# A change to a kernel

A Trainium2 kernel in Tile. Each change is traced through the code before it is run; then its result is given, and at the end why.

## The inputs

From the reference program:

~~~python
D_MODEL = 1024
BATCH = 1
SEQ = 128
DEPTH = 2
DEC_BATCH = 1
DEC_SEQ = 1024
PAST_LEN = 128
GRID_W = 64
EPS = 1e-6
ROPE_BASE = 10000.0
BLOCK = 128
NEG_INF = -1e30
D_RNN = 1024
RNN_BLOCKS = 8
RNN_BW = D_RNN // RNN_BLOCKS
CONV_W = 4
CONV_LEFT = (CONV_W - 1) // 2
LRU_C = 8.0
MLA_HEADS = 8
MLA_NOPE = 64
MLA_ROPE = 32
MLA_V = 64
Q_LORA = 384
KV_LORA = 256
MLA_WIDTH = MLA_HEADS * MLA_V
SWA_HEADS = 8
SWA_KV_HEADS = 2
SWA_GROUPS = SWA_HEADS // SWA_KV_HEADS
SWA_HD = 64
WINDOW = 128
SWA_WIDTH = SWA_HEADS * SWA_HD
N_BRANCH = 3
D_IN = (2 * D_RNN + Q_LORA + KV_LORA + MLA_ROPE + MLA_WIDTH
        + SWA_HEADS * SWA_HD + 2 * SWA_KV_HEADS * SWA_HD + SWA_WIDTH + N_BRANCH * D_MODEL)
kernel_name = "hybrid_flow_backbone_step"
~~~

The reference program's inputs, by name, type and shape:

~~~text
x_prompt: float32 [1, 128, 1024]
x_sample: float32 [1, 1024, 1024]
cache_mla_ckv: float32 [1, 2, 128, 256]
cache_mla_krope: float32 [1, 2, 128, 32]
cache_swa_k: float32 [1, 2, 128, 2, 64]
cache_swa_v: float32 [1, 2, 128, 2, 64]
state_rglru: float32 [1, 2, 2, 1024]
c: float32 [1, 1024]
c_ctx: float32 [1024]
w_mod: float32 [2, 1024, 3072]
b_mod: float32 [2, 3072]
g_norm: float32 [2, 1024]
w_in: float32 [2, 1024, 7584]
conv_w: float32 [2, 4, 1024]
conv_b: float32 [2, 1024]
lru_wa: float32 [2, 2, 8, 128, 128]
lru_ba: float32 [2, 2, 1024]
lru_wi: float32 [2, 2, 8, 128, 128]
lru_bi: float32 [2, 2, 1024]
lru_lam: float32 [2, 2, 1024]
mla_q_norm: float32 [2, 384]
mla_w_uq: float32 [2, 384, 768]
mla_kv_norm: float32 [2, 256]
mla_w_ukv: float32 [2, 256, 1024]
swa_sink: float32 [2, 8]
w_br_rnn: float32 [2, 1024, 1024]
w_br_mla: float32 [2, 512, 1024]
w_br_swa: float32 [2, 512, 1024]
w_out: float32 [2, 1024, 1024]
final_norm: float32 [1024]
~~~

## The kernel

This version passes the check below. Parts that the changes do not touch are left out, as marked.

~~~python
from contextlib import ExitStack
import numpy as np
import concourse.bass as bass
import concourse.tile as tile
from concourse import mybir
from concourse.masks import make_identity
F32 = mybir.dt.float32
F32R = mybir.dt.float32r
ACT = mybir.ActivationFunctionType
ALU = mybir.AluOpType
AX = mybir.AxisListType
PSUM = bass.MemoryType.PSUM
DRAM = bass.MemoryType.DRAM
P = 128
D = 1024
KT = 8
T = 1152
NL = 1024
NT = 9
CH = 384
NCH = 3
# ... lines 22 to 28 left out
RF = (0,) * 5 + (2,) + (1,) * 11 + (6,)
# ... lines 30 to 35 left out
def _backbone(ctx, tc, nc, a, depth):
    def pool(name, bufs=1, side="left", space=None, stack=ctx):
        kw = {} if space is None else {"space": space}
        if space is None:
            kw["side"] = side
        return stack.enter_context(tc.tile_pool(name=name, bufs=bufs, reuse_waits="tile", **kw))
    base = pool("base")
    wp = pool("wp", bufs=2)
    dr = pool("dr", space=DRAM)
    psd = pool("psd", bufs=2, space=PSUM)
    def f(x):
        return x.bitcast(F32)
    def split(hi, lo, src, hi_eng="act", lo_eng="dve"):
        if hi_eng == "act":
            nc.scalar.copy(out=hi, in_=src)
        elif hi_eng == "dve":
            nc.vector.tensor_copy(out=hi, in_=src)
        else:
            nc.gpsimd.tensor_copy(out=hi, in_=src)
        eng = nc.vector if lo_eng == "dve" else nc.gpsimd
        eng.tensor_tensor(out=lo, in0=src, in1=f(hi), op=ALU.subtract)
    def wload(src, nk, n, nm, lo_eng="pool", fp=None):
        raw = wp.tile([P, 8, P], F32, tag="wr", name=f"wr_{nm}")
        wq, t = (wp, "w") if fp is None else (fp, "f")
        hi = wq.tile([P, 8, P], F32R, tag=t + "h", name=f"wh_{nm}")
        lo = wq.tile([P, 8, P], F32R, tag=t + "l", name=f"wl_{nm}")
        def view(t):
            return t.rearrange("p k n -> p (k n)")[:, 0:nk * n].rearrange("p (k n) -> p k n", k=nk)
        raw, hi, lo = view(raw), view(hi), view(lo)
        nc.sync.dma_start(out=raw, in_=src)
        split(hi, lo, raw, "act", lo_eng)
        return hi, lo
    def mm3(ps, terms):
        n = 0
        last = 3 * len(terms) - 1
        for (ah, al), (bh, bl) in terms:
            for x, y in ((ah, bh), (ah, bl), (al, bh)):
                nc.tensor.matmul(ps, x, y, start=n == 0, stop=n == last)
                n += 1
    ident = base.tile([P, P], F32, name="ident")
    make_identity(nc, ident)
    ident_r = base.tile([P, P], F32R, name="ident_r")
    nc.vector.tensor_copy(out=ident_r, in_=ident)
    ones = base.tile([P, P], F32, name="ones")
    nc.vector.memset(ones, 1.0)
    eps_t = base.tile([P, 1], F32, name="eps_t")
    nc.vector.memset(eps_t, EPS)
    tiny_t = base.tile([P, 1], F32, name="tiny_t")
    nc.vector.memset(tiny_t, float(2.0 ** -100))
    mhalf = base.tile([P, 1], F32, name="mhalf")
    nc.vector.memset(mhalf, -0.5)
    e_t = base.tile([P, 16], F32, name="e_t")
# ... lines 88 to 90 left out
    mask = base.tile([P, 2, P], F32R, name="mask")
    nc.vector.tensor_copy(out=mask, in_=mask_f)
    fn = base.tile([P, 8], F32, name="fn")
    nc.sync.dma_start(out=fn, in_=a["fnorm"])
    rg = base.tile([P, depth, 2, 8], F32, name="rg")
    cond = base.tile([P, 8, 2], F32, name="cond")
    nc.sync.dma_start(out=cond, in_=a["cond"])
# ... lines 98 to 118 stand in the diff
                    st["ps"] = psd.tile([P, 512], F32, tag="d", name=f"mod{l}_{c}")
# ... lines 120 to 125 stand in the diff
                    return
                mr = base.tile([4, 512], F32, tag="mr", name=f"mr{l}_{c}", bufs=1)
                nc.scalar.copy(out=mr, in_=ps[0:4, :])
                ps = psd.tile([P, 512], F32, tag="d", name=f"modT{l}_{c}")
                for i in range(4):
                    nc.tensor.transpose(ps[:, 4 * i:4 * i + 4], mr[:, i * P:(i + 1) * P], ident[0:4, 0:4])
                mo = base.tile([P, 4, 4], F32, tag="mo", name=f"mo{l}_{c}", bufs=2)
                nc.vector.tensor_copy(out=mo, in_=ps[:, 0:16].rearrange("p (a b) -> p a b", b=4))
                nc.vector.tensor_tensor(
                    out=mo[:, :, 0:2], in0=mo[:, :, 0:2],
                    in1=sv[:, V_BMOD + 4 * c:V_BMOD + 4 * c + 4].unsqueeze(2).to_broadcast([P, 4, 2]), op=ALU.add)
                nc.vector.tensor_tensor(out=mod[:, 4 * c:4 * c + 4], in0=mo[:, :, 0:2], in1=mo[:, :, 2:4], op=ALU.add)
                if c == 3:
                    nc.vector.scalar_tensor_tensor(
                        out=ga, in0=mod[:, 8:16, :], scalar=1.0,
                        in1=sv[:, V_G:V_G + 8].unsqueeze(2).to_broadcast([P, 8, 2]), op0=ALU.add, op1=ALU.mult)
            return setup, [piece]
        def decay():
            lam = sv[:, V_LAM:V_LAM + 16]
            na = base.tile([P, 16], F32, tag="sp", name=f"na{l}", bufs=6)
            nc.vector.scalar_tensor_tensor(out=na, in0=lam, scalar=-1.0, in1=lam, op0=ALU.mult, op1=ALU.min)
            ex = base.tile([P, 16], F32, tag="sp", name=f"ex{l}", bufs=6)
            nc.gpsimd.tensor_tensor(out=ex, in0=e_t, in1=na, op=ALU.pow)
            den = base.tile([P, 16], F32, tag="sp", name=f"den{l}", bufs=6)
            nc.vector.tensor_scalar(out=den, in0=ex, scalar1=2.0, scalar2=None, op0=ALU.add)
            nc.vector.reciprocal(out=den, in_=den)
            s = base.tile([P, 16], F32, tag="sp", name=f"s{l}", bufs=6)
            nc.vector.tensor_tensor(out=s, in0=ex, in1=den, op=ALU.mult)
            s2 = base.tile([P, 16], F32, tag="sp", name=f"s2{l}", bufs=6)
            nc.vector.tensor_tensor(out=s2, in0=s, in1=s, op=ALU.mult)
            acc = base.tile([P, 16], F32, tag="sp", name=f"acc{l}", bufs=6)
            nc.vector.memset(acc, 1.0 / 17.0)
            for n in (15, 13, 11, 9, 7, 5, 3, 1):
                nc.vector.tensor_tensor(out=acc, in0=acc, in1=s2, op=ALU.mult)
                nc.vector.tensor_scalar(out=acc, in0=acc, scalar1=1.0 / n, scalar2=None, op0=ALU.add)
            nc.vector.tensor_tensor(out=acc, in0=acc, in1=s, op=ALU.mult)
            ng = base.tile([P, 16], F32, tag="sp", name=f"ng{l}", bufs=6)
# ... lines 163 to 169 stand in the diff
            nxt = None
            for j, pc in enumerate(pieces):
                if j == 0 and i + 1 < len(units):
                    nxt = units[i + 1][0]()
                pc(w)
                yield
            w = nxt
    def segs(c):
        if c < 2:
            return ((0, CH, 0),)
        return ((0, NL - 2 * CH, 0), (NL - 2 * CH, CH, 1))
    def rstd_of(sp, pp, ptag, xt, nm):
        acc = sp.tile([P, CH], F32, tag="ssa", name=f"ssa{nm}")
        for k in range(KT):
            if k == 0:
                nc.scalar.activation(out=acc, in_=xt[:, 0], func=ACT.Square)
                continue
            sq = sp.tile([P, CH], F32, tag="sq", name=f"sq{nm}_{k}", bufs=2)
            nc.scalar.activation(out=sq, in_=xt[:, k], func=ACT.Square)
            nc.vector.tensor_tensor(out=acc, in0=acc, in1=sq, op=ALU.add)
        ps = pp.tile([P, 512], F32, tag=ptag, name=f"ss{nm}")
        r3 = sp.tile([P, 3], F32, tag="r3", name=f"r3{nm}", bufs=2)
        for i in range(3):
            nc.tensor.matmul(ps[:, i:i + 1], acc[:, i * P:(i + 1) * P], ones[:, 0:1], start=True, stop=True)
        nc.vector.tensor_scalar(out=r3, in0=ps[:, 0:3], scalar1=1.0 / D, scalar2=EPS, op0=ALU.mult, op1=ALU.add)
        nc.gpsimd.tensor_tensor(out=r3, in0=r3, in1=mhalf.to_broadcast([P, 3]), op=ALU.pow)
        dg = sp.tile([P, 3, P], F32, tag="dg", name=f"dg{nm}")
        for i in range(3):
            nc.vector.tensor_scalar(out=dg[:, i], in0=ident, scalar1=r3[:, i:i + 1], scalar2=None, op0=ALU.mult)
        ps = pp.tile([P, 512], F32, tag=ptag, name=f"rb{nm}")
        for i in range(3):
            nc.tensor.matmul(ps[:, i * P:(i + 1) * P], ones, dg[:, i], start=True, stop=True)
# ... lines 202 to 231 stand in the diff
        yr_d = [dr.tile([P, T], F32, name=f"yr{l}_{m}") for m in range(8)]
        gm_d = [dr.tile([P, T], F32, name=f"gm{l}_{m}") for m in range(4)]
        gs_d = dr.tile([P, 4, T], F32, name=f"gs{l}")
        sg_d = [dr.tile([P, T], F32, name=f"sg{l}_{m}") for m in range(24)]
        u_d = [dr.tile([P, T], F32, name=f"u{l}_{m}") for m in range(8)]
# ... lines 237 to 241 left out
        ym_d = [dr.tile([P, T], F32, name=f"ym{l}_{m}") for m in range(4)]
        ys_d = dr.tile([P, 4, T], F32, name=f"ys{l}")
        def hchunk(k, c):
            return H[c][0][:, k], H[c][1][:, k]
        def htok(k, t):
            c, o = t // 3, (t % 3) * P
            return H[c][0][:, k, o:o + P], H[c][1][:, k, o:o + P]
        def in_unit(tag, m, evac, fp=None):
            def setup():
                return wload(a["w_fm"][l, m], KT, P, f"in{l}_{m}", fp=fp)
            def piece(c, w):
                wh, wl = w
                ps = psr.tile([P, 512], F32, tag=tag, name=f"in{l}_{m}_{c}")
                mm3(ps[:, 0:CH], [((wh[:, k], wl[:, k]), hchunk(k, c)) for k in range(KT)])
                evac(c, ps[:, 0:CH])
            return setup, [lambda w, c=c: piece(c, w) for c in range(NCH)]
        with ExitStack() as rst:
            rp = pool(f"rnn{l}", stack=rst)
            tp = pool(f"tm{l}", stack=rst)
            fp = pool(f"fw{l}", bufs=2, stack=rst)
            ep = pool(f"ev{l}", bufs=2, stack=rst)
            psr = pool(f"psr{l}", bufs=3, space=PSUM, stack=rst)
# ... lines 264 to 272 left out
            def rnn_units(ft):
# ... lines 274 to 298 left out
                def gate(d, g, c, w):
# ... lines 300 to 309 left out
                    nc.scalar.activation(out=dst[:, c0:c1], in_=ps[:, 0:c1 - c0], func=ACT.Sigmoid,
                                         bias=sv[:, vb + 8 * d + ft:vb + 8 * d + ft + 1])
# ... lines 312 to 315 left out
                def scan():
# ... lines 317 to 331 left out
                    for d in range(2):
                        nc.vector.tensor_tensor(out=ii[d], in0=ii[d], in1=tt[d], op=ALU.mult)
                        for s0, s1, ctxp in ((0, NL, False), (CTX, CTX + P, True)):
# ... lines 335 to 337 left out
                            init = 0.0 if ctxp else sv[:, V_H0 + 8 * d + ft:V_H0 + 8 * d + ft + 1]
# ... lines 339 to 348 left out
            def tm_unit(gi, evac):
                off, n = TM[gi]
                def setup():
                    wh = tp.tile([P, KT, 384], F32R, tag="twh", name=f"twh{l}_{gi}")
                    wl = tp.tile([P, KT, 384], F32R, tag="twl", name=f"twl{l}_{gi}")
                    for q in range(4):
                        raw = wp.tile([P, 8, P], F32, tag="wr", name=f"twr{l}_{gi}_{q}")
                        raw = raw.rearrange("p a b -> p (a b)")[:, 0:2 * n].rearrange("p (k n) -> p k n", k=2)
                        nc.sync.dma_start(out=raw, in_=a["w_tm"][l, :, 2 * q:2 * q + 2, off:off + n])
                        split(wh[:, 2 * q:2 * q + 2, 0:n], wl[:, 2 * q:2 * q + 2, 0:n], raw, "act", "pool")
                    return wh, wl
                def piece(t, w):
                    wh, wl = w
                    ps = psr.tile([P, 512], F32, tag="b", name=f"tm{l}_{gi}_{t}")
                    mm3(ps[:, 0:n], [(htok(k, t), (wh[:, k, 0:n], wl[:, k, 0:n])) for k in range(KT)])
                    evac(t, ps[:, 0:n])
# ... lines 365 to 385 left out
            def rope_rows(ps, nb, t, ct, st, out, nm):
                b3 = ps.rearrange("p (b e) -> p b e", e=64)
                o3 = out.rearrange("p (b e) -> p b e", e=64)
                tmp = ep.tile([P, 256], F32, tag="rt", name=f"rt{nm}")
# ... lines 390 to 392 left out
                for j in range(4):
                    i = j ^ 1
                    sbc = rope[:, t, st, 16 * j:16 * j + 16].unsqueeze(1).to_broadcast([P, nb, 16])
                    nc.vector.tensor_tensor(out=o3[:, :, 16 * j:16 * j + 16], in0=b3[:, :, 16 * i:16 * i + 16],
                                            in1=sbc, op=ALU.mult)
                nc.gpsimd.tensor_tensor(out=out, in0=out, in1=tmp[:, 0:nb * 64], op=ALU.add)
            def ev_qs(half):
                def go(t, ps):
# ... lines 401 to 404 left out
                    else:
                        nc.scalar.activation(out=o[:, 0:256], in_=ps, func=ACT.Copy, scale=0.125)
# ... lines 407 to 424 left out
                return go
            def ev_sig(dst):
                def go(c, ps):
                    o = ep.tile([P, 384], F32, tag="eo", name="osg")
                    nc.scalar.activation(out=o, in_=ps, func=ACT.Sigmoid)
# ... lines 430 to 438 stand in the diff
                if i < 4:
                    fill.append(in_unit("b", 16 + i, ev_silu(gm_d[i]), fp))
# ... lines 441 to 454 stand in the diff
                for _ in R:
                    pass
        hst.close()
        def merge(pp, tag, sp, name, nk, wsrc, ys, br, first, whole, store):
            def unit(m):
                r = {}
                def setup():
                    return wload(wsrc[m], nk, P, f"{name}{l}_{m}")
                def load(tag, src, c):
                    if not whole:
                        t = sp.tile([P, CH], F32, tag=tag, name=f"{tag}{name}{l}_{m}_{c}")
                        nc.sync.dma_start(out=t, in_=src[:, c * CH:(c + 1) * CH])
                        return t
                    if c == 0:
                        r[tag] = sp.tile([P, T], F32, tag=tag, name=f"{tag}{name}{l}_{m}", bufs=2)
                        nc.sync.dma_start(out=r[tag], in_=src)
                    return r[tag][:, c * CH:(c + 1) * CH]
                def piece(c, w):
                    wh, wl = w
                    cs = slice(c * CH, (c + 1) * CH)
                    sg = load("msg", sg_d[8 * br + m], c)
                    uo = None if first else load("muo", u_d[m], c)
                    ps = pp.tile([P, 512], F32, tag=tag, name=f"mg{name}{l}_{m}_{c}")
                    mm3(ps[:, 0:CH], [((wh[:, k], wl[:, k]), (ys[k][0][:, cs], ys[k][1][:, cs])) for k in range(nk)])
                    nc.vector.tensor_tensor(out=sg, in0=ps[:, 0:CH], in1=sg, op=ALU.mult)
                    if not first:
                        nc.gpsimd.tensor_tensor(out=sg, in0=sg, in1=uo, op=ALU.add)
                    if store is not None:
                        store(m, c, cs, sg)
                    elif not whole:
                        nc.sync.dma_start(out=u_d[m][:, cs], in_=sg)
                    elif c == NCH - 1:
                        nc.sync.dma_start(out=u_d[m], in_=r["msg"])
                return setup, [lambda w, c=c: piece(c, w) for c in range(NCH)]
            return stream([unit(m) for m in range(8)])
        with ExitStack() as ast:
            mp = pool(f"mla{l}", side="right", stack=ast)
            mst = ExitStack()
            yp = pool(f"yrp{l}", stack=mst)
            sp = pool(f"yrs{l}", bufs=3, stack=mst)
            ps6 = pool(f"ps6{l}", bufs=4, space=PSUM, stack=mst)
            ys = []
            for k in range(8):
                raw = sp.tile([P, T], F32, tag="yraw", name=f"yraw{l}_{k}", bufs=2)
                nc.sync.dma_start(out=raw, in_=yr_d[k])
                yh = yp.tile([P, T], F32R, tag=f"yh{k}", name=f"yh{l}_{k}")
                yl = yp.tile([P, T], F32R, tag=f"yl{k}", name=f"yl{l}_{k}")
# ... lines 502 to 552 left out
            KK = []
            for d in range(3):
                KK.append((mp.tile([P, 1280], F32R, name=f"kh{l}_{d}"), mp.tile([P, 1280], F32R, name=f"kl{l}_{d}")))
            for g0 in range(0, 10, 2):
# ... lines 557 to 559 left out
                cs = slice(g0 * P, (g0 + 2) * P)
                for d in range(3):
                    rs = slice(64, 128) if d == 0 else slice(0, 64)
# ... lines 563 to 576 left out
            st = {}
            def gen_k(p):
                wh, wl = wload(a["w_uk"][l, p], 2, P, f"uk{l}_{p}")
                def piece(c0, c1):
                    ps = psd.tile([P, 512], F32, tag="d", name=f"k{l}_{p}_{c0}")
                    n = c1 - c0
                    mm3(ps[:, 0:n], [((wh[:, k], wl[:, k]), (ckh[:, k, c0:c1], ckl[:, k, c0:c1])) for k in range(2)])
                    for d in range(2):
                        rs = slice(64 * d, 64 * d + 64)
                        kh, kl = kk_of(2 * p + d)
                        nc.scalar.copy(out=kh[rs, c0:c1], in_=ps[rs, 0:n])
                        nc.vector.tensor_tensor(out=kl[rs, c0:c1], in0=ps[rs, 0:n], in1=f(kh[rs, c0:c1]), op=ALU.subtract)
                return [lambda c=c: piece(*c) for c in ((0, 512), (512, 1024), (1024, 1280))]
            def gen_q(h):
                wh, wl = wload(a["w_uq"][l, h], 3, P, f"uq{l}_{h}")
# ... lines 592 to 594 left out
                def piece(c):
                    cs = slice(c * CH, (c + 1) * CH)
                    ps = psd.tile([P, 512], F32, tag="d", name=f"q{l}_{h}_{c}")
                    mm3(ps[:, 0:CH], [((wh[:, k], wl[:, k]), (cqh[:, k, cs], cql[:, k, cs])) for k in range(3)])
                    qf = mq.tile([P, CH], F32, tag="qf", name=f"qf{l}_{h}_{c}")
                    nc.vector.tensor_tensor(out=qf, in0=ps[:, 0:CH], in1=tab[:, h % 2, cs], op=ALU.mult)
                    split(qh[:, cs], ql[:, cs], qf, "act", "pool")
                return [lambda c=c: piece(c) for c in range(NCH)]
            def gen_v(g):
                wh, wl = wload(a["w_uv"][l, g], 2, 256, f"uv{l}_{g}")
                st["V", g] = {}
                def piece(t):
                    ps = psd.tile([P, 512], F32, tag="d", name=f"v{l}_{g}_{t}")
                    cs = slice(t * P, (t + 1) * P)
                    mm3(ps[:, 0:256], [((ckh[:, k, cs], ckl[:, k, cs]), (wh[:, k], wl[:, k])) for k in range(2)])
                    v = mq.tile([P, 4, P], F32R, tag="v", name=f"v{l}_{g}_{t}", bufs=11)
                    p4 = ps[:, 0:256].rearrange("p (h e) -> p h e", e=64)
                    for d in range(2):
                        ho = 64 * d
                        nc.scalar.copy(out=v[:, d::2, ho:ho + 64], in_=p4[:, d::2, :])
                    for d in range(2):
                        ho, lo = 64 * d, 64 * (1 - d)
                        nc.vector.tensor_tensor(out=v[:, d::2, lo:lo + 64], in0=p4[:, d::2, :],
                                                in1=f(v[:, d::2, ho:ho + 64]), op=ALU.subtract)
                    st["V", g][t] = v
                return [lambda t=t: piece(t) for t in range(10)]
            def soft_pieces(u):
# ... lines 622 to 624 left out
                if pr == 3:
                    pts.append(mq.tile([P, P], F32, tag="pc", name=f"pc{l}_{h}"))
# ... lines 627 to 634 left out
                def finish(i, Ss, first):
                    mx = mxs[i]
                    m = mx[:, 0:1]
                    if len(Ss) == 2:
                        m = mx[:, 2:3]
                        nc.vector.tensor_tensor(out=m, in0=mx[:, 0:1], in1=mx[:, 1:2], op=ALU.min)
                    for e in (range(len(Ss)) if first == 0 else (1, 0)):
                        S, k0 = Ss[e]
                        nc.scalar.activation(out=pts[i][:, k0:k0 + S.shape[-1]], in_=S, func=ACT.Exp, bias=m,
                                             accum_out=mx[:, 3 + e:4 + e])
                    if len(Ss) == 2:
                        nc.vector.tensor_tensor(out=mx[:, 3:4], in0=mx[:, 3:4], in1=mx[:, 4:5], op=ALU.add)
                    nc.vector.reciprocal(out=mx[:, 5:6], in_=mx[:, 3:4])
                    nc.gpsimd.tensor_scalar(out=pts[i], in0=pts[i], scalar1=mx[:, 5:6], scalar2=1.0, op0=ALU.mult, op1=ALU.mult)
# ... lines 649 to 672 left out
            def attend_pieces(u):
# ... lines 674 to 677 left out
                nm = f"{l}_{h}_{pr}"
                cs = slice(pr * 256, pr * 256 + n)
                d = h % 2
                rs, ro = slice(64 * d, 64 * d + 64), slice(64 - 64 * d, 128 - 64 * d)
# ... lines 682 to 698 left out
                def pv(j):
# ... lines 700 to 702 left out
                    for i, k in enumerate((2 * j, 2 * j + 1)):
                        if k < 9:
                            for e, x in enumerate(parts[j]):
# ... lines 706 to 709 left out
                    if pr == 3:
                        for e, x in enumerate(parts[j]):
                            nc.tensor.matmul(O[:, 256:384], V[9][:, h % 4, :], x[:, 256:384], start=e == 0, stop=e == 1)
                    tmp = mq.tile([P, CH], F32, tag="ot", name=f"ot{nm}", bufs=1)
                    gt = mq.tile([P, CH], F32, tag="gt", name=f"gt{nm}")
                    nc.sync.dma_start(out=gt[rs, 0:n], in_=gm_d[h // 2][rs, cs])
                    nc.scalar.copy(out=tmp[rs, 0:n], in_=O[ro, 0:n])
                    yt = mq.tile([P, CH], F32, tag="y", name=f"y{nm}", bufs=1)
                    nc.vector.tensor_tensor(out=yt[rs, 0:n], in0=O[rs, 0:n], in1=tmp[rs, 0:n], op=ALU.add)
                    nc.gpsimd.tensor_tensor(out=yt[rs, 0:n], in0=yt[rs, 0:n], in1=gt[rs, 0:n], op=ALU.mult)
                    nc.sync.dma_start(out=ym_d[h // 2][rs, cs], in_=yt[rs, 0:n])
                return [lambda j=j: tr(j) for j in range(5)], [lambda j=j: pv(j) for j in range(5)]
            units = [(h, pr) for h in range(8) for pr in range(4)]
            with tc.manual_schedule(engines={mybir.EngineType.PE}):
# ... lines 724 to 728 left out
                for i, u in enumerate(units):
# ... lines 730 to 742 left out
                    if W or i + 1 == len(units):
                        order += tail + W[6:]
                        tail = []
                    for pc in order:
                        pc()
# ... lines 748 to 753 stand in the diff
            KH = [swp.tile([P, 1280], F32R, name=f"skh{l}_{g}") for g in range(2)]
            KL = [swp.tile([P, 1280], F32R, name=f"skl{l}_{g}") for g in range(2)]
            VV = swp.tile([P, 10, 2, P], F32R, name=f"sv{l}")
            snk = swp.tile([P, 8], F32, name=f"snk{l}")
            qt, soft = {}, {}
            def kv_src(t):
                if t == 8:
                    return a["c_k"][l], a["c_v"][l]
# ... lines 762 to 779 stand in the diff
                for g in range(2):
                    nc.scalar.copy(out=VV[:, :, g, 64 * g:64 * g + 64], in_=vr[:, :, 64 * g:64 * g + 64])
                for g in range(2):
                    nc.vector.tensor_tensor(out=VV[:, :, g, 64 - 64 * g:128 - 64 * g], in0=vr[:, :, 64 * g:64 * g + 64],
                                            in1=f(VV[:, :, g, 64 * g:64 * g + 64]), op=ALU.subtract)
            def k_prep(t0):
                kk = qt.pop(("k", t0))
                ps = psd.tile([P, 512], F32, tag="d", name=f"skt{l}_{t0}")
                for g in range(2):
                    for i in range(2):
                        o = (2 * g + i) * P
                        nc.tensor.transpose(ps[:, o:o + P], kk[:, i, g].rearrange("p a e -> p (a e)"), ident)
                cs = slice(t0 * P, (t0 + 2) * P)
                for g in range(2):
                    nc.scalar.copy(out=KH[g][:, cs], in_=ps[:, 256 * g:256 * g + 256])
                for g in range(2):
                    nc.vector.tensor_tensor(out=KL[g][0:64, cs], in0=ps[0:64, 256 * g:256 * g + 256], in1=f(KH[g][0:64, cs]),
# ... lines 797 to 803 stand in the diff
                nc.scalar.copy(out=q, in_=ps)
                nc.vector.tensor_tensor(out=q[64:128], in0=ps[64:128], in1=f(q[64:128]), op=ALU.subtract)
                qt[t, g] = q
            def blocks_of(n):
                return [b for b in (n - 1, n, n + 1) if 0 <= b < 8] + [8] if n < 8 else [9]
            def s_soft(n, g):
                blocks = blocks_of(n)
                w = len(blocks) * P
                mx = sq.tile([P, 4, 4], F32, tag="mx", name=f"smx{l}_{n}_{g}", bufs=4)
# ... lines 813 to 815 left out
                for i, b in enumerate(blocks):
                    if runs and runs[-1][1] + runs[-1][2] == b:
                        runs[-1][2] += 1
                    else:
                        runs.append([i, b, 1])
                def head(j):
                    h = 4 * g + j
                    S = psw.tile([P, 512], F32, tag="s", name=f"ss{l}_{n}_{h}", bufs=3)
                    q = qt[n, g][:, j * P:(j + 1) * P]
                    for i, b, cnt in runs:
                        o = S[:, i * P:(i + cnt) * P]
                        ks = slice(b * P, (b + cnt) * P)
# ... lines 828 to 831 left out
                        for z, (ii, bb) in enumerate(msk):
# ... lines 833 to 837 left out
                    pt = sq.tile([P, 512], F32, tag="pt", name=f"spt{l}_{n}_{h}", bufs=12)
                    nc.scalar.activation(out=pt[:, 0:w], in_=S[:, 0:w], func=ACT.Exp, bias=mx[:, 0, j:j + 1],
                                         accum_out=mx[:, 1, j:j + 1])
                    pts.append(pt)
                    if j == 3:
                        nc.vector.tensor_tensor(out=mx[:, 2], in0=snk[:, 4 * g:4 * g + 4], in1=mx[:, 0], op=ALU.add)
                        nc.scalar.activation(out=mx[:, 2], in_=mx[:, 2], func=ACT.Exp)
                        nc.vector.tensor_tensor(out=mx[:, 1], in0=mx[:, 1], in1=mx[:, 2], op=ALU.add)
# ... lines 846 to 850 left out
            def s_attend(n, g):
# ... lines 852 to 869 left out
                def pv(i):
# ... lines 871 to 878 left out
                    rs, ro = slice(64 * g, 64 * g + 64), slice(64 - 64 * g, 128 - 64 * g)
# ... lines 880 to 892 left out
            for k in range(4):
                raw = sp.tile([P, T], F32, tag="yraw", name=f"ymraw{l}_{k}", bufs=1)
                nc.sync.dma_start(out=raw, in_=ym_d[k])
                yh = ymp.tile([P, T], F32R, name=f"ymh{l}_{k}")
                yl = ymp.tile([P, T], F32R, name=f"yml{l}_{k}")
                split(yh, yl, raw, "act", "pool" if k % 2 else "dve")
                ym.append((yh, yl))
            M = merge(psw, "m", sp, "mla", 4, a["w_br_mla"][l], ym, 1, False, True, None)
# ... lines 901 to 904 left out
            with tc.manual_schedule(engines={mybir.EngineType.PE}):
# ... lines 906 to 925 left out
                for i, (n, g) in enumerate(su):
# ... lines 927 to 930 left out
                        q_load(su[i + 4][0])
                    m1 = [lambda: mg(1)]
                    m2 = [lambda i=i: mg(2 if i >= 12 else 1 if i % 4 == 0 else 0)]
                    order = (Tp[0:1] + S[0:1] + Tp[1:2] + S[1:2] + Vp[0:1] + Tp[2:3] + m1 + Vp[1:2] + S[2:3] +
                             Tp[3:4] + Vp[2:3] + Qp + S[3:4] + m2 + Vp[3:])
# ... lines 936 to 992 stand in the diff
        H = H2
        L = Ln
    nc.sync.dma_start(out=a["o_rg"], in_=rg)
def _tables():
    def tables(rot):
# ... lines 998 to 1008 left out
    cs, ss = tables(64)
    s = np.float32(96.0 ** -0.5)
    nope = np.full((64, T), s, np.float32)
    co = np.full((32, T), s, np.float32)
    si = np.zeros((32, T), np.float32)
    co[:, :NL] = cm.T * s
    si[:, :NL] = sm.T * s
    ev = np.concatenate([nope, co, si])
    od = np.concatenate([co, si, nope])
    qtab = np.ascontiguousarray(np.stack([ev, od], axis=1))
    rope_k = np.stack([cm.reshape(8, P, 32), sm.reshape(8, P, 32)], axis=2).transpose(1, 0, 2, 3)
    rope_s = np.stack([cs.reshape(8, P, 64), ss.reshape(8, P, 64)], axis=2).transpose(1, 0, 2, 3)
# ... lines 1021 to 1023 left out
    mask = np.stack([lowm, upm], axis=1)
    c = np.ascontiguousarray
    return {"qtab": c(qtab), "rope_k": c(rope_k), "rope_s": c(rope_s), "mask": c(mask)}
def _layout(i):
# ... lines 1028 to 1030 left out
    out = {"x": c(x.T.reshape(KT, P, T).transpose(1, 0, 2))}
# ... lines 1032 to 1035 left out
    wm = i["w_mod"].reshape(dep, 4, 2, P, 6, 512)
    out["w_mod"] = c(wm.transpose(0, 4, 1, 3, 2, 5))
    def mt(w):
        lead, kk, n = w.shape[:-2], w.shape[-2] // P, w.shape[-1] // P
# ... lines 1040 to 1064 left out
    sv = np.zeros((dep, P, V_N), np.float32)
# ... lines 1066 to 1104 left out
~~~

## The check

Each version is built for the chip and then run in the instruction-level simulator with its race detector on. The run must end, and the outputs must be finite and agree with the reference within bounds. A version can fail by a data race, a semaphore race, a deadlock, NaN or inf, wrong values, a read of memory that it has not written, or a refusal by the build. The simulator fills memory that was never written with NaN and refuses most reads of bytes that still belong to an earlier tile. Tile gives a tile its slot at its first write; tiles of one tag take their slots in the order in which the code first writes them, while other ready work may be reordered; a deadlock over slots is found when the kernel is built.

## Change 1, to the kernel above

~~~diff
--- before.py
+++ after.py
@@ -98,21 +98,28 @@
     sc = base.tile([P, 8, 2], F32, name="sc")
     nc.scalar.activation(out=sc, in_=cond, func=ACT.Sigmoid)
     nc.vector.tensor_tensor(out=sc, in0=sc, in1=cond, op=ALU.mult)
+    scf = base.tile([P, 8, 4], F32, name="scf")
+    nc.vector.memset(scf, 0.0)
+    nc.vector.tensor_copy(out=scf[:, :, 0:2], in_=sc)
     sc4 = base.tile([P, 8, 4], F32R, name="sc4")
     nc.vector.tensor_copy(out=sc4[:, :, 0:2], in_=sc)
     nc.vector.tensor_tensor(out=sc4[:, :, 2:4], in0=sc, in1=f(sc4[:, :, 0:2]), op=ALU.subtract)
-    def prepare(l, fp=None):
+    def prepare(l, fp):
         sv = base.tile([P, V_N], F32, tag="sv", name=f"sv{l}", bufs=2)
         nc.sync.dma_start(out=sv, in_=a["sv"][l])
         mod = base.tile([P, 24, 2], F32, tag="mod", name=f"mod{l}", bufs=2)
         ga = base.tile([P, 8, 2], F32, tag="ga", name=f"ga{l}", bufs=2)
         s4 = base.tile([P, 16], F32, tag="s4", name=f"s4{l}", bufs=2)
         m8 = base.tile([P, 16], F32, tag="m8", name=f"m8{l}", bufs=2)
-        st = {}
+        st = {"fp": fp}
         def unit(c, q):
+            direct = l == 0 and c < 4
             def setup():
-                st["w"] = wload(a["w_mod"][l, c, q], 2, 512, f"wm{l}_{c}_{q}", "dve" if fp is None and q % 2 else "pool", fp)
-                return st["w"]
+                if direct:
+                    w = fp.tile([P, 2, 512], F32, tag="wm", name=f"wm{c}_{q}", bufs=6)
+                    nc.sync.dma_start(out=w, in_=a["w_mod"][l, c, q])
+                    return w, None
+                return wload(a["w_mod"][l, c, q], 2, 512, f"wm{l}_{c}_{q}", fp=st["fp"])
             def piece(w):
                 wh, wl = w
                 if q == 0:
@@ -120,6 +127,9 @@
                 ps = st["ps"]
                 for k in range(2):
                     kk = 2 * q + k
+                    if direct:
+                        nc.tensor.matmul(ps[0:4, :], scf[:, kk, :], wh[:, k, :], start=kk == 0, stop=kk == 7)
+                        continue
                     nc.tensor.matmul(ps[0:4, :], sc4[:, kk, :], wh[:, k, :], start=kk == 0, stop=False)
                     nc.tensor.matmul(ps[0:4, :], sc4[:, kk, :], wl[:, k, :], start=False, stop=kk == 7)
                 if q < 3:
@@ -163,7 +173,7 @@
             nc.vector.tensor_scalar(out=ng, in0=lam, scalar1=-4.0, scalar2=0.0, op0=ALU.mult, op1=ALU.max)
             nc.vector.scalar_tensor_tensor(out=s4, in0=acc, scalar=8.0, in1=ng, op0=ALU.mult, op1=ALU.add)
             nc.vector.tensor_scalar(out=m8, in0=s4, scalar1=-2.0, scalar2=None, op0=ALU.mult)
-        return {"sv": sv, "mod": mod, "ga": ga, "s4": s4, "m8": m8}, [unit(c, q) for c in range(6) for q in range(4)], decay
+        return {"sv": sv, "mod": mod, "ga": ga, "s4": s4, "m8": m8, "st": st}, [unit(c, q) for c in range(6) for q in range(4)], decay
     def stream(units):
         w = units[0][0]()
         for i, (_, pieces) in enumerate(units):
@@ -202,30 +212,47 @@
         rs = sp.tile([P, CH], F32, tag="rs", name=f"rs{nm}")
         nc.scalar.copy(out=rs, in_=ps[:, 0:CH])
         return rs
-    def make_h(sp, pp, ptag, hp, xt, c, L, nm):
-        rs = rstd_of(sp, pp, ptag, xt, nm)
+    def make_h(sp, hp, xt, rs, c, L, nm):
         hh = hp.tile([P, KT, CH], F32R, tag=f"h{c}", name=f"hh{nm}")
         hl = hp.tile([P, KT, CH], F32R, tag=f"l{c}", name=f"hl{nm}")
         for k in range(KT):
-            ht = sp.tile([P, CH], F32, tag="ht", name=f"ht{nm}_{k}", bufs=2)
-            nc.vector.tensor_tensor(out=ht, in0=xt[:, k], in1=rs, op=ALU.mult)
+            if rs is None:
+                ht = xt[:, k]
+            else:
+                ht = sp.tile([P, CH], F32, tag="ht", name=f"ht{nm}_{k}", bufs=3)
+                nc.vector.tensor_tensor(out=ht, in0=xt[:, k], in1=rs, op=ALU.mult)
             for s0, s1, w in segs(c):
-                nc.scalar.activation(out=ht[:, s0:s1], in_=ht[:, s0:s1], func=ACT.Identity,
-                                     scale=L["ga"][:, k, w:w + 1], bias=L["mod"][:, k, w:w + 1])
-            split(hh[:, k], hl[:, k], ht, "act", "dve")
+                sc, sh = L["ga"][:, k, w:w + 1], L["mod"][:, k, w:w + 1]
+                nc.scalar.activation(out=hh[:, k, s0:s1], in_=ht[:, s0:s1], func=ACT.Identity, scale=sc, bias=sh)
+                nc.gpsimd.tensor_scalar(out=ht[:, s0:s1], in0=ht[:, s0:s1], scalar1=sc, scalar2=sh,
+                                        op0=ALU.mult, op1=ALU.add)
+            nc.vector.tensor_tensor(out=hl[:, k], in0=ht, in1=f(hh[:, k]), op=ALU.subtract)
         return hh, hl
-    L, mod_units, decay = prepare(0)
-    for setup, pieces in mod_units:
-        pieces[0](setup())
-    decay()
     hst = ExitStack()
     hp = pool("hp0", side="right", stack=hst)
     H = []
-    with tc.tile_pool(name="init", bufs=2, reuse_waits="tile") as sp:
+    with ExitStack() as ist:
+        sp = pool("init", bufs=2, stack=ist)
+        psi = pool("psi", bufs=2, space=PSUM, stack=ist)
+        xts = [sp.tile([P, KT, CH], F32, tag="xt", name=f"xt{c}", bufs=3) for c in range(NCH)]
+        def load_x(c):
+            nc.sync.dma_start(out=xts[c], in_=a["x"][:, :, c * CH:(c + 1) * CH])
+        def norm_x(c):
+            rs = rstd_of(sp, psi, "i", xts[c], f"i{c}")
+            for k in range(KT):
+                nc.vector.tensor_tensor(out=xts[c][:, k], in0=xts[c][:, k], in1=rs, op=ALU.mult)
+        load_x(0)
+        L, mod_units, decay = prepare(0, sp)
+        for i, (setup, pieces) in enumerate(mod_units[:16]):
+            pieces[0](setup())
+            if i in (4, 10):
+                load_x(1 if i == 4 else 2)
         for c in range(NCH):
-            xt = sp.tile([P, KT, CH], F32, tag="xt", name=f"xt{c}")
-            nc.sync.dma_start(out=xt, in_=a["x"][:, :, c * CH:(c + 1) * CH])
-            H.append(make_h(sp, psd, "d", hp, xt, c, L, f"i{c}"))
+            norm_x(c)
+        for c in range(NCH):
+            H.append(make_h(sp, hp, xts[c], None, c, L, f"i{c}"))
+        decay()
+        mod_units = mod_units[16:]
     for l in range(depth):
         sv = L["sv"]
         xsrc = a["x"] if l == 0 else xdr
@@ -430,9 +457,11 @@
                     nc.sync.dma_start(out=dst[:, c * CH:(c + 1) * CH], in_=o)
                 return go
             tms = (ev_cq, ev_ck, ev_qs(0), ev_qs(1), ev_kv)
-            Ln, mod_units, decay = prepare(l + 1, fp) if l + 1 < depth else (None, [], None)
+            L["st"]["fp"] = fp
+            Ln, more, decay = prepare(l + 1, fp) if l + 1 < depth else (None, [], None)
             if decay:
                 decay()
+            mod_units = mod_units + more
             fill = []
             for i in range(5):
                 fill.append(tm_unit(i, tms[i]))
@@ -441,14 +470,14 @@
                     fill.append(in_unit("b", 20 + i, ev_silu(gs_d[:, i]), fp))
             for m in range(24):
                 fill.append(in_unit("b", 24 + m, ev_sig(sg_d[m]), fp))
-                fill += mod_units[m:m + 1]
+                fill += mod_units[m:m + 1] + mod_units[24 + m:25 + m]
             F = stream(fill)
             R = stream([u for ft in range(8) for u in rnn_units(ft)])
             with tc.manual_schedule(engines={mybir.EngineType.PE}):
                 for ft in range(8):
                     for i in range(18):
                         next(R)
-                        for _ in range(RF[i]):
+                        for _ in range(5 if l and ft == 0 and i == 1 else RF[i]):
                             next(F, None)
                 for _ in F:
                     pass
@@ -748,6 +777,7 @@
         with ExitStack() as sst:
             ymp = pool(f"ymp{l}", side="right", stack=sst)
             sp = pool(f"mgs{l}", bufs=2, side="right", stack=sst)
+            sqa = pool(f"swaa{l}", bufs=2, stack=sst)
             swp = pool(f"swa{l}", stack=sst)
             sq = pool(f"swaq{l}", bufs=2, stack=sst)
             psw = pool(f"psw{l}", bufs=2, space=PSUM, stack=sst)
@@ -762,18 +792,18 @@
                 s = kv_d[min(t, 8)]
                 return s[:, 0:P], s[:, P:2 * P]
             def q_load(t):
-                qr = sq.tile([P, 8, 2, 64], F32, tag="qr", name=f"qr{l}_{t}")
+                qr = sqa.tile([P, 8, 2, 64], F32, tag="qr", name=f"qr{l}_{t}")
                 for i in range(2):
                     nc.sync.dma_start(out=qr[:, :, i, :], in_=qs_d[t].rearrange("p (h e) -> p h e", e=64))
                 qt["raw", t] = qr
             def k_load(t0):
-                kk = sq.tile([P, 2, 2, 2, 64], F32, tag="kk", name=f"kk{l}_{t0}")
+                kk = sqa.tile([P, 2, 2, 2, 64], F32, tag="kk", name=f"kk{l}_{t0}")
                 for t in (t0, t0 + 1):
                     for i in range(2):
                         nc.sync.dma_start(out=kk[:, t - t0, :, i, :], in_=kv_src(t)[0].rearrange("p (g e) -> p g e", g=2))
                 qt["k", t0] = kk
             def v_load():
-                vr = sq.tile([P, 10, P], F32, tag="vr", name=f"vr{l}", bufs=1)
+                vr = sqa.tile([P, 10, P], F32, tag="vr", name=f"vr{l}", bufs=1)
                 nc.sync.dma_start(out=vr[:, 0:8], in_=kv_d[0:8].rearrange("t p e -> p t e")[:, :, P:2 * P])
                 for t in (8, 9):
                     nc.sync.dma_start(out=vr[:, t], in_=kv_src(t)[1])
@@ -797,7 +827,7 @@
                                             op=ALU.subtract)
             def q_prep(t, g):
                 qr = qt["raw", t]
-                q = sq.tile([P, 512], F32R, tag="qt", name=f"qt{l}_{t}_{g}", bufs=5)
+                q = sqa.tile([P, 512], F32R, tag="qt", name=f"qt{l}_{t}_{g}", bufs=5)
                 ps = psd.tile([P, 512], F32, tag="d", name=f"sqt{l}_{t}_{g}")
                 for i in range(4):
                     nc.tensor.transpose(ps[:, i * P:(i + 1) * P], qr[:, 4 * g + i].rearrange("p a e -> p (a e)"), ident)
@@ -936,57 +966,82 @@
                     for pc in order:
                         pc()
                 mg(24)
+        mod_units = []
         fst = ExitStack()
         hst = ExitStack()
         hp = pool(f"hp{l + 1}", side="right", stack=hst)
         UH = [hp.tile([P, KT, CH], F32R, tag=f"h{c}", name=f"uh{l}_{c}") for c in range(NCH)]
         UL = [hp.tile([P, KT, CH], F32R, tag=f"l{c}", name=f"ul{l}_{c}") for c in range(NCH)]
         ps6 = pool(f"psf{l}", bufs=6, space=PSUM, stack=fst)
-        with ExitStack() as wst:
-            ysp = pool(f"ysp{l}", stack=wst)
-            sp = pool(f"sws{l}", bufs=3, stack=wst)
-            ysw = []
-            for k in range(4):
-                raw = sp.tile([P, T], F32, tag="yraw", name=f"ysraw{l}_{k}", bufs=2)
-                nc.sync.dma_start(out=raw, in_=ys_d[:, k, :])
-                yh = ysp.tile([P, T], F32R, name=f"ysh{l}_{k}")
-                yl = ysp.tile([P, T], F32R, name=f"ysl{l}_{k}")
-                split(yh, yl, raw, "act", "pool")
-                ysw.append((yh, yl))
-            def keep_u(m, c, cs, sg):
-                split(UH[c][:, m], UL[c][:, m], sg, "act", "dve")
-            for _ in merge(ps6, "f", sp, "swa", 4, a["w_br_swa"][l], ysw, 2, False, True, keep_u):
-                pass
+        ysp = pool(f"ysp{l}", bufs=2, stack=fst)
+        sp = pool(f"sws{l}", bufs=3, stack=fst)
+        fp = pool(f"fp{l}", stack=fst)
         last = l + 1 == depth
         if not last:
             xdr = dr.tile([P, KT, T], F32, name=f"x{l + 1}")
-        fp = pool(f"fp{l}", stack=fst)
         H2 = [None] * NCH
-        for chunks in ((0, 1), (2,)):
-            xn = {c: fp.tile([P, KT, CH], F32, tag="xn", name=f"xn{l}_{c}", bufs=2) for c in chunks}
-            for m in range(KT):
-                wh, wl = wload(a["w_out"][l, m], KT, P, f"wo{l}_{m}_{chunks[0]}")
-                for c in chunks:
-                    cs = slice(c * CH, (c + 1) * CH)
-                    xo = fp.tile([P, CH], F32, tag="xo", name=f"xo{l}_{m}_{c}", bufs=3)
-                    nc.sync.dma_start(out=xo, in_=xsrc[:, m, cs])
-                    ps = ps6.tile([P, 512], F32, tag="f", name=f"wo{l}_{m}_{c}")
-                    mm3(ps[:, 0:CH], [((wh[:, k], wl[:, k]), (UH[c][:, k], UL[c][:, k])) for k in range(KT)])
-                    for s0, s1, w in segs(c):
-                        nc.vector.scalar_tensor_tensor(out=xn[c][:, m, s0:s1], in0=ps[:, s0:s1],
-                                                       scalar=L["mod"][:, 16 + m, w:w + 1], in1=xo[:, s0:s1],
-                                                       op0=ALU.mult, op1=ALU.add)
-                    if not last:
-                        nc.sync.dma_start(out=xdr[:, m, cs], in_=xn[c][:, m])
-            for c in chunks:
+        xn = [None] * NCH
+        ysw = [None] * NCH
+        def load_y(c):
+            raw = ysp.tile([P, 4, CH], F32, tag="yr", name=f"ysraw{l}_{c}", bufs=1)
+            nc.sync.dma_start(out=raw, in_=ys_d[:, :, c * CH:(c + 1) * CH])
+            yh = ysp.tile([P, 4, CH], F32R, tag="yh", name=f"ysh{l}_{c}")
+            yl = ysp.tile([P, 4, CH], F32R, tag="yl", name=f"ysl{l}_{c}")
+            split(yh, yl, raw, "act", "dve")
+            ysw[c] = yh, yl
+        def swa_unit(m, c):
+            cs = slice(c * CH, (c + 1) * CH)
+            def setup():
+                return wload(a["w_br_swa"][l, m], 4, P, f"swa{l}_{m}_{c}")
+            def piece(w):
+                sg = sp.tile([P, CH], F32, tag="msg", name=f"msgs{l}_{m}_{c}")
+                nc.sync.dma_start(out=sg, in_=sg_d[16 + m][:, cs])
+                uo = sp.tile([P, CH], F32, tag="muo", name=f"muos{l}_{m}_{c}")
+                nc.sync.dma_start(out=uo, in_=u_d[m][:, cs])
+                ps = ps6.tile([P, 512], F32, tag="f", name=f"mgs{l}_{m}_{c}")
+                yh, yl = ysw[c]
+                mm3(ps[:, 0:CH], [((w[0][:, k], w[1][:, k]), (yh[:, k], yl[:, k])) for k in range(4)])
+                nc.vector.tensor_tensor(out=sg, in0=ps[:, 0:CH], in1=sg, op=ALU.mult)
+                nc.gpsimd.tensor_tensor(out=sg, in0=sg, in1=uo, op=ALU.add)
+                split(UH[c][:, m], UL[c][:, m], sg, "act", "dve")
+            return setup, [piece]
+        def out_unit(m, chunks):
+            def setup():
+                return wload(a["w_out"][l, m], KT, P, f"wo{l}_{m}_{chunks[0]}")
+            def piece(c, w):
+                cs = slice(c * CH, (c + 1) * CH)
+                if m == 0:
+                    xn[c] = fp.tile([P, KT, CH], F32, tag="xn", name=f"xn{l}_{c}", bufs=2)
+                xo = fp.tile([P, CH], F32, tag="xo", name=f"xo{l}_{m}_{c}", bufs=3)
+                nc.sync.dma_start(out=xo, in_=xsrc[:, m, cs])
+                ps = ps6.tile([P, 512], F32, tag="f", name=f"wo{l}_{m}_{c}")
+                mm3(ps[:, 0:CH], [((w[0][:, k], w[1][:, k]), (UH[c][:, k], UL[c][:, k])) for k in range(KT)])
+                for s0, s1, w_ in segs(c):
+                    nc.vector.scalar_tensor_tensor(out=xn[c][:, m, s0:s1], in0=ps[:, s0:s1],
+                                                   scalar=L["mod"][:, 16 + m, w_:w_ + 1], in1=xo[:, s0:s1],
+                                                   op0=ALU.mult, op1=ALU.add)
                 if not last:
-                    H2[c] = make_h(fp, ps6, "f", hp, xn[c], c, Ln, f"h{l}_{c}")
-                else:
-                    rs = rstd_of(fp, ps6, "f", xn[c], f"y{c}")
-                    for k in range(KT):
-                        nc.vector.scalar_tensor_tensor(out=xn[c][:, k], in0=xn[c][:, k], scalar=fn[:, k:k + 1], in1=rs,
-                                                       op0=ALU.mult, op1=ALU.mult)
-                        nc.sync.dma_start(out=a["o_y"][:, k, c * CH:(c + 1) * CH], in_=xn[c][:, k])
+                    nc.sync.dma_start(out=xdr[:, m, cs], in_=xn[c][:, m])
+            return setup, [lambda w, c=c: piece(c, w) for c in chunks]
+        def finish(c):
+            rs = rstd_of(fp, ps6, "f", xn[c], f"y{l}_{c}")
+            if not last:
+                H2[c] = make_h(fp, hp, xn[c], rs, c, Ln, f"h{l}_{c}")
+                return
+            for k in range(KT):
+                nc.vector.scalar_tensor_tensor(out=xn[c][:, k], in0=xn[c][:, k], scalar=fn[:, k:k + 1], in1=rs,
+                                               op0=ALU.mult, op1=ALU.mult)
+                nc.sync.dma_start(out=a["o_y"][:, k, c * CH:(c + 1) * CH], in_=xn[c][:, k])
+        load_y(0)
+        load_y(1)
+        for _ in stream([swa_unit(m, c) for c in range(2) for m in range(8)] + [out_unit(m, (0, 1)) for m in range(8)]):
+            pass
+        load_y(2)
+        finish(0)
+        finish(1)
+        for _ in stream([swa_unit(m, 2) for m in range(8)] + [out_unit(m, (2,)) for m in range(8)]):
+            pass
+        finish(2)
         fst.close()
         if last:
             hst.close()
~~~

### Trace

**Step 1. The hunks in order.**
- `scf` [P,8,4] F32 is added in `base`, memset to 0, with columns 0:2 copied from `sc`.
- `prepare(l, fp)` gains `st = {"fp": fp}` and a `direct` path for l=0, c<4: tag `wm`, 6 slots, F32 weights, one matmul per k instead of two.
- `prepare` also returns `"st"`.
- `make_h` takes `rs`. ACT writes `hh`, Pool rewrites `ht` in place, and DVE writes `hl`.
- The init block opens `init` and `psi` (2 banks), uses three `xt` slots, runs 16 mod units, and leaves `mod_units[16:]`.
- The fill stream takes `mod_units[m]` and `mod_units[24+m]`. Layer 1 makes five F calls at ft 0, i=1.
- The SWA tags `qr`, `kk`, `vr`, `qt` move to the new pool `sqa`.
- The tail gets per-chunk `load_y`, `swa_unit`, `out_unit` and `finish`, with `ps6`, `ysp`, `sp` and `fp` held in `fst`.

**Step 2. The direct modulation.** `w = fp.tile([P, 2, 512]...)` is filled from `a["w_mod"][l, c, q]`. `_layout` transposes (dep,4,2,P,6,512) by (0,4,1,3,2,5) to (dep,6,4,P,2,512), so the slice is [P,2,512] and the shapes agree. The matmul has `scf[:, kk, :]` as [128,4] and `wh[:, k, :]` as [128,512], both F32, into rows 0:4 of one bank. `start=kk == 0` and `stop=kk == 7` cover q=0..3 once. `continue` skips `wl`, which is None. Later, `mo[:, :, 0:2] + mo[:, :, 2:4]` reads rows 2 and 3. Are they defined? `nc.vector.memset(scf, 0.0)` makes those columns zero, so the products there are zero and the sum is right.

**Step 3. Init order.** `xts` only names tiles; first writes come in the order load_x(0), then 1 after unit 4, then 2 after unit 10. Three slots serve three tiles. Units 0..15 are c=0..3, so `ga` is made at c==3 from `mod[:, 8:16]`, which c=2 and 3 wrote. `norm_x` uses `ssa`, `sq`, `r3`, `dg`, `rs` and two `psi` banks; each `ss` tile is read by DVE before the next tile needs its slot. `make_h` follows with ga and mod columns 0:8 present. `decay()` precedes the layer loop, so `s4` and `m8` exist. PSUM use is psd 2 plus psi 2. Init SBUF is about 36 KiB of `xt`, 24 KiB of `wm` and some 12 KiB of scratch, beside 72 KiB in `hp0`; this is less than the tail added up in Step 9.

**Step 4. The new make_h.** For each segment ACT writes `hh[:, k, s0:s1]` from `ht`, then Pool executes `tensor_scalar` in place with [P,1] operands `sc` and `sh`. Could Pool overwrite before ACT reads? Both name the same tile, and Tile orders that write after read. All Pool operands are in SBUF, which the GPSIMD page requires, since Pool has no PSUM access. For c=2 the segments are 0:256 and 256:384, covering 384 before `hl[:, k]` is formed. ACT and Pool may round differently, but `hl = ht - f(hh)` absorbs the difference, so the pair represents `ht`. With `rs is None`, `ht` is a slice of `xts[c]`, not read again.

**Step 5. Remaining mod units.** At l=0, `mod_units` has 8 left plus 24, so 32. m=0 appends index 0 (layer 0, c4 q0) and index 24 (layer 1, c4 q0). m=7 appends 7 and 31. m=8..23 append 8..23, which are layer 1 c0..c3. All 32 appear once. Layer 1 thus does c4, c5 first; `ga` at its c==3 still follows c=2 and 3. Each layer owns its `st`, so `st["ps"]` cannot be mixed. `L["st"]["fp"] = fp` gives layer 0's late setups the live pool. At the layer end `mod_units = []`, so layer 1 sees an empty list, and its L, which is `Ln`, carries `"st"`.

**Step 6. Do two open groups exhaust psd?** At m=0, mod0 c4 takes slot 0 and mod1 c4 slot 1 of tag `d`; both stay open until m=3. At m=3, mod0 finishes, `mr` copies it out, and modT0 needs a slot: mod0's is free after that copy. Then mod1 finishes, copies, and modT1 takes the slot that this releases or the other one. m=4 repeats with c=5. No request there depends on later PE work. Separate banks keep the `start` flags apart; the PSUM page limits clearing to one bank. A third user of `d` between m=0 and m=3 would be stuck. The fill units there are `in_unit("b", ...)`, from `psr`. The tile line of `gate` is left out; `psr` with three buffers over two tags would take exactly the other six banks, but the gate's tag is not visible. This stays an open risk.

**Step 7. Five early F calls in layer 1.** Unit 1 is `in_unit("b", 16)`, whose weights take slots of `fp`; the next `twh` belongs to unit 3, set up at piece 12, after unit 0's ninth piece, so later R loads through `wr` do not wait behind it. The new counts are pieces 0..4 at i=1, 5 and 6 at i=5, 7 at i=6, and 8 at i=7. Other waits of R's loads are not excluded, and R's units are left out.

**Step 8. SWA pool move.** Each printed tile under `qr`, `kk`, `vr` and `qt` changes pool with the same counts, default 2, `vr` 1, `qt` 5. Total bytes are unchanged, and `sqa` closes with `sst`.

**Step 9. Tail space.** Per partition: ysp 6144 + 4×6144 = 30720; sws 6×1536 = 9216; fp has xn 24576, xo 4608, ht 4608, sq 3072, and ssa, dg, rs 4608, about 41500. With hp 73728 and wp 24576 the sum is about 179700 bytes. The printed part of `base` is a few KiB, against about 208 KiB usable. PSUM is 6 + 2 banks.

**Step 10. Tail dependences.** `load_y(0)` and `load_y(1)` fill both `yh` slots; `load_y(2)` comes after all units that read chunk 0. `xn` has two slots; chunk 2's first write follows `finish(0)` in code, whose reads release slot 0. `hh` for chunk 0 shares tag `h0` with `UH[0]`; its first write follows every `out_unit(m, (0, 1))`. For c=2, `UH[2]` is written by `swa_unit(m, 2)` for m=0..7 before `out_unit(m, (2,))`. `u_d[m]` was stored in full at c==2 by the MLA merge, drained by `mg(24)`. `mod[:, 16 + m]` for layer 0 comes from c=4, 5, complete in the fill. `stream` sets up one unit ahead, matching two `w` slots.

**Step 11. Weighing.** No certain fault appears. The riskiest new access is the pair of open groups in `psd`, closed on printed lines by `nc.scalar.copy(out=mr, in_=ps[0:4, :])` releasing the slot before `modT`. Should the version fail, a slot deadlock around the hidden R units is the likeliest form. The forecast is a pass.

Verdict before the run: it passes the check (chance of passing: 80 in 100).

### Result

The version passed the check.

## Why change 1 passed

A near version read memory that it had not written, or went out of bounds:

~~~text
RuntimeError: Attempt to read data for sbuf tensor xt1_111 (id: 22) accessed memory that's uninitialized
~~~

From that version to this one:

~~~diff
--- before.py
+++ after.py
@@ -247,5 +247,5 @@
             pieces[0](setup())
             if i in (4, 10):
-                load_x(i // 5)
+                load_x(1 if i == 4 else 2)
         for c in range(NCH):
             norm_x(c)
~~~

The easiest break is in which chunk each delayed load fills. `xts` names three tiles under tag `xt` without writing them. Before `norm_x`, only `load_x` writes them, and the three `norm_x(c)` calls then read all three and rewrite them in place.

`load_x(0)` stands before the modulation units. Inside the loop over 16 units, `if i in (4, 10):` fires twice, and `load_x(1 if i == 4 else 2)` gives 1, then 2. So every chunk of `a["x"]` lands in its own tile before `norm_x` reads it, and `bufs=3` gives each tile a slot.

The near version had `load_x(i // 5)`. There 4 // 5 is 0 and 10 // 5 is 2: chunk 0 is loaded a second time, chunk 2 once, chunk 1 never. In `norm_x(1)` the first access of that tile is then the `ACT.Square` of `xt[:, 0]` in `rstd_of`. The message names that tile, `xt1_111`, as uninitialized; the reading instruction is not named, so this `Square` is the likely one.

The deciding rule is in the code and the checker's stated terms: each tile needs its write before its first read. Tile orders accesses that exist but cannot supply a missing load.

On a chip. No chip run of this version is shown, and a pass in the simulator leaves that open.

The trace in hindsight. The forecast was right. Step 3 decided it: first writes in the order `load_x(0)`, "then 1 after unit 4, then 2 after unit 10". It checked the values but did not name the index as a risk.

Step 6 left the gate's PSUM tag open and step 7 the loads of the `R` units; both rested on left-out lines. The passing build settles that neither deadlocks here. Step 9 took `base` only from its printed part; its listed tail pools recount to 179712 bytes, and the build found room.

To carry over. When loads are moved into a loop and their index is computed from the loop counter, evaluate it at every trip that fires and confirm that each tile read afterwards receives its own load.
